# A change to a kernel

A Trainium2 kernel in raw Bass. Each change is traced through the code before it is run; then its result is given, and at the end why.

## The inputs

From the reference program:

~~~python
D_MODEL = 1024
BATCH = 1
SEQ = 512
DEPTH = 2
MIX_WIDTH = 2 * D_MODEL
HEAD_DIM = 64
BLOCK = 128
SWA_HEADS = (MIX_WIDTH // 4) // HEAD_DIM
SWA_KV_HEADS = SWA_HEADS // 4
SWA_WINDOW = 128
FOX_HEADS = (MIX_WIDTH // 4) // HEAD_DIM
SSM_HEAD_DIM = 64
SSM_HEADS = (MIX_WIDTH // 2) // SSM_HEAD_DIM
SSM_GROUPS = 2
SSM_STATE = 128
SSM_CONV = 4
SSM_CHUNK = 128
MEM_TOKENS = 256
MEM_HEADS = 4
MEM_HEAD_DIM = D_MODEL // MEM_HEADS
ROPE_THETA = 10000.0
EPS = 1e-6
NEG_INF = -1e30
SWA_W = SWA_HEADS * HEAD_DIM
SWA_KV_W = SWA_KV_HEADS * HEAD_DIM
FOX_W = FOX_HEADS * HEAD_DIM
SSM_W = SSM_HEADS * SSM_HEAD_DIM
SSM_BC_W = SSM_GROUPS * SSM_STATE
SSM_CONV_W = SSM_W + 2 * SSM_BC_W
IN_SPLITS = (SWA_W, SWA_KV_W, SWA_KV_W, SWA_W,
             FOX_W, FOX_W, FOX_W, FOX_HEADS, FOX_W,
             SSM_W, SSM_CONV_W, SSM_HEADS)
IN_W = SWA_W + 2 * SWA_KV_W + SWA_W + 4 * FOX_W + FOX_HEADS + SSM_W + SSM_CONV_W + SSM_HEADS
GRID_W = 64
CTX_LEN = 256
NA_HEADS = 6
def setup_inputs(seed=0):
    out = dict(first_inputs(seed))
    for name, value in second_inputs(seed + 1).items():
        if name != "x":
            out[name + "_2"] = value
    return out
def setup_inputs(seed=0):
    import zlib
    import numpy as np
    out = dict(_drawn_inputs(seed))
    spreads = {}
    factors = {'swa_sinks': 8.0,
     'ssm_norm_w': 2.934,
     'norm_xq_w': 8.0,
     'norm_mem_w': 8.0,
     'ctx_2': 2.879,
     'na_q_norm_2': 8.0,
     'na_k_norm_2': 8.0,
     'na_rpb_2': 6.704,
     'hg_norm_2': 2.961}
    for name, (base, spread) in spreads.items():
        noise = np.random.default_rng([zlib.crc32(name.encode()), seed]).standard_normal(out[name].shape)
        drawn = base * np.exp(spread * noise) if base else spread * noise
        out[name] = jnp.asarray(drawn.astype(out[name].dtype))
    for name, factor in factors.items():
        out[name] = (out[name] * factor).astype(out[name].dtype)
    return out
~~~

## The kernel

This version passes the check below. Parts that the changes do not touch are left out, as marked.

~~~python
import concourse.bass as bass
from concourse import mybir
from contextlib import ExitStack
import numpy as np
P = 128
D_MODEL, SEQ, DEPTH, MEM, CTX = 1024, 512, 2, 256, 256
KT = D_MODEL // P
ALL = SEQ + CTX
HD = 64
EPS = 1e-6
NEG = -1e30
GRID, NA_COLS, RPB_ROWS = 64, 16, 15
# ... lines 13 to 16 left out
C_IDENT, C_ONES, C_HEADS, C_ROT1, C_ROT2 = 0, 128, 256, 384, 512
# ... lines 18 to 24 left out
N_CONST = C_TOKEN + ALL // P
# ... lines 26 to 35 left out
def build(nc, names, out):
    f32 = mybir.dt.float32
    ALU, ACT, AX = mybir.AluOpType, mybir.ActivationFunctionType, mybir.AxisListType
    T = SEQ
    ctx = ExitStack()
    with ctx:
# ... lines 42 to 51 left out
        const = sb("const", N_CONST)
# ... lines 53 to 57 left out
        cond = sb("cond", 256)
# ... lines 59 to 67 left out
        banks = [ctx.enter_context(nc.psum_tensor(f"bank{i}", [P, 512], f32)) for i in range(6)]
# ... lines 69 to 77 left out
        def sem(name):
            return ctx.enter_context(nc.semaphore(name))
# ... lines 80 to 100 left out
        forget_in = [sem(f"forget_in{n}") for n in range(2)]
        swa_done = sem("swa_done")
        zeros_stored = sem("zeros_stored")
        rows_scaled = sem("rows_scaled")
        rows_added = sem("rows_added")
# ... lines 106 to 111 stand in the diff
        differences_ready = sem("differences_ready")
        key_exp_ready = sem("key_exp_ready")
        level_exp = sem("level_exp")
        scaled_by_pool = sem("scaled_by_pool")
        top_full = sem("top_full")
# ... lines 117 to 124 left out
        full_for_act, full_for_dve = sem("full_for_act"), sem("full_for_dve")
        freed_by_act, freed_by_dve = sem("freed_by_act"), sem("freed_by_dve")
# ... lines 127 to 132 left out
        operand_ready = sem("operand_ready")
# ... lines 134 to 136 left out
        act_input = sem("act_input")
        act_output = sem("act_output")
# ... lines 139 to 176 left out
        class Engine:
            def __init__(self, eng, step):
                self.eng, self.step, self.done, self.awaited = eng, step, {}, {}
            def nth(self, s):
                self.awaited[s.name] = self.awaited.get(s.name, 0) + 1
                return self.awaited[s.name]
# ... lines 183 to 185 left out
            def link(self, ins, s=None, wait=True):
                s = s or self.step
                self.done[s.name] = self.done.get(s.name, 0) + 1
                ins.then_inc(s, 1)
                if wait:
                    self.eng.wait_ge(s, self.done[s.name])
# ... lines 192 to 274 left out
        def _(sp):
# ... lines 276 to 278 left out
            sp.dma_start(const[:, 0:C_LEVEL], names["consts"][:, 0:C_LEVEL]).then_inc(first_consts_in, 16)
# ... lines 280 to 283 left out
            for blk, l, phase in ORDER:
# ... lines 285 to 288 left out
                for n in range(UNITS[phase]):
                    if phase == "na" and n == 6:
# ... lines 291 to 293 left out
                        sp.dma_start(work[:, RPB_AT:RPB_AT + RPB_WIDTH], names["bias"][l]).then_inc(table_in, 16)
                    if unit == RING:
                        sp.dma_start(const[:, C_LEVEL:N_CONST], names["consts"][:, C_LEVEL:N_CONST]).then_inc(rest_in, 16)
# ... lines 297 to 309 left out
            for f in range(KT):
                sp.wait_ge(result_ready, f + 1)
                sp.dma_start(out[f * P:(f + 1) * P, :], x[:, f, 0:T]).then_inc(out_done, 16)
            sp.wait_ge(out_done, 16 * KT)
        def par1(l, at, n=1, rows=slice(0, P)):
            return par[rows, l * N_PAR1 + at:l * N_PAR1 + at + n]
# ... lines 316 to 322 stand in the diff
        prev = h_sb[:, 0:3072].rearrange("p (c n) -> p c n", c=3)
        xs_dec = h_sb[:, 3072:4096].rearrange("p (r n) -> p r n", r=2)
        e_off = h_sb[:, 4096:5120].rearrange("p (r n) -> p r n", r=2)
        diff = h_sb[:, 5120:6144].rearrange("p (r n) -> p r n", r=2)
        m_dec = [prob[:, n * T:(n + 1) * T] for n in range(3)] + [levels_sb[:, 0:T]]
        c_off = [probT[:, n * T:(n + 1) * T] for n in range(3)] + [levels_sb[:, T:2 * T]]
        cbm = cpad[:, 0:1024].rearrange("p (g n) -> p g n", g=2)
        gates = flat(11264, T)
        quarter_sums = flat(12288, ALL)
        acs = flat(11776, T)
        gtmp = flat(12288, T)
        tok = small[:, 0:192]
        w_st, chunk_decay = small[:, 192:256], small[:, 256:320]
        a_neg = small[FD, 320:321]
# ... lines 337 to 346 left out
        SPANS = (slice(0, T), slice(T, ALL))
# ... lines 348 to 490 left out
        def pe_second(pe, me, claim, freed, all_read, mm, weights, project, project_tokens, quarter_squares, add_quarters, attention, unit):
            def project2(b, src, reader="act", fresh=False, parts=range(2)):
# ... lines 493 to 495 left out
                for s in parts:
# ... lines 497 to 502 left out
                    ins.then_inc(full_for_act if reader == "act" else full_for_dve, 1)
            def tokens2(b, src, grid=None):
# ... lines 505 to 507 left out
                for j in range(6):
# ... lines 509 to 514 left out
                    if j in (3, 5):
                        ins.then_inc(full_for_act, 1)
# ... lines 517 to 523 left out
            def tile_ready():
                pe.wait_ge(operand_ready, me.nth(operand_ready))
            def hgrn(l):
                hn = head_norm_at(l)
                def head_sums():
                    pe.wait_ge(squares_ready, me.nth(squares_ready))
                    for s in parts_of(l):
                        claim(6 + s, "act")
                        mm(banks[6 + s][:, 0:(T, CTX)[s]], cst(C_HEADS), hn[:, SPANS[s]], True,
                           True).then_inc(full_for_act, 1)
                def turn_keys(i):
                    pe.wait_ge(key_exp_ready, 6 * l + i + 1)
                    for s in range(2):
# ... lines 537 to 542 left out
                        ins.then_inc(full_for_act, 1)
# ... lines 544 to 576 left out
                def outputs(i, ci, made):
# ... lines 578 to 599 left out
                    if d == 1 and ci == N_CH - 1:
                        ins.then_inc(full_for_act, 1)
# ... lines 602 to 636 left out
            def out2(l, head_sums):
# ... lines 638 to 650 left out
                pe.wait_ge(operand_ready, me.nth(operand_ready))
# ... lines 652 to 664 left out
            def experts(both):
                n_tok = 6 if both else 4
                w = weights()
                for s in range(1 + both):
# ... lines 669 to 675 left out
                    ins.then_inc(full_for_act, 1)
                parts_read = freed["act"]
                def turn_tokens(groups):
                    for n in groups:
# ... lines 680 to 684 left out
                        ins.then_inc(full_for_act, 1)
# ... lines 686 to 692 left out
                pe.wait_ge(operand_ready, me.nth(operand_ready))
# ... lines 694 to 701 left out
                pe.wait_ge(operand_ready, me.nth(operand_ready))
# ... lines 703 to 709 left out
                def slot_tokens():
                    pe.wait_ge(one_hot_ready, me.nth(one_hot_ready))
# ... lines 712 to 718 left out
                def turn_rows():
                    at["rows"] = at.get("rows", 0) + 1
                    for n in range(2 * (2 + both)):
# ... lines 722 to 728 left out
                        ins.then_inc(full_for_act, 1)
                    return freed["act"]
                def transpose_one_hots(q):
                    for n in [*(n for n, _ in spread_of(both, q)), *[2] * both]:
# ... lines 733 to 736 left out
                        ins.then_inc(full_for_act, 1)
# ... lines 738 to 747 left out
                def expert_pass(what, operand, rounds, reader, between=None):
                    base = first_bank[what]
                    groups = slot_groups(both)
                    for r in range(rounds):
                        w = []
                        for g, (bank, wide, members) in enumerate(groups):
# ... lines 754 to 766 left out
                            if r == rounds - 1:
                                ins.then_inc(full_for_act if reader == "act" else full_for_dve, 1)
# ... lines 769 to 781 left out
                def transpose_hidden():
                    for n, (m, _, _) in enumerate(slot_groups(both)):
                        pe.wait_ge(operand_ready, me.nth(operand_ready))
# ... lines 785 to 788 left out
                        ins.then_inc(full_for_act, 1)
# ... lines 790 to 845 left out
            def second_layer(l):
                norms()
                def head_sum(n):
                    pe.wait_ge(squares_ready, me.nth(squares_ready))
                    for s in head_parts(l, n):
                        claim(4 + s, "act")
                        mm(banks[4 + s][:, 0:(T, CTX)[s]], cst(C_HEADS), head_sq[n][:, SPANS[s]], True,
                           True).then_inc(full_for_act, 1)
                def rotation(n):
                    pe.wait_ge(head_ready, me.nth(head_ready))
# ... lines 856 to 886 left out
                pe.wait_ge(operand_ready, me.nth(operand_ready))
# ... lines 888 to 901 left out
        def act_second(act, me, A, bank_full, evacuate, squares, quarters, deviations, logs, attention):
            def await_input():
                act.wait_ge(act_input, me.nth(act_input))
            def norms(l, shift, both=True, fresh=True):
# ... lines 906 to 917 left out
                for s in range(1 + both):
                    for k in range(KT):
# ... lines 920 to 924 left out
                        else:
                            me.link(A(o, o, ACT.Identity, bias=modc(l, shift, k, s)), operand_ready, wait=False)
# ... lines 927 to 934 left out
            def gate_logs(d):
# ... lines 936 to 944 left out
                me.link(A(e, e, ACT.Ln, bias=1.0), act_output, wait=False)
            def gate_keys(d):
                for n in range(3):
# ... lines 948 to 951 left out
                    me.link(A(e, e, ACT.Ln, bias=1.0), act_output, wait=False)
            def difference(i):
                if i == 0:
                    await_input()
                else:
                    act.wait_ge(differences_ready, me.nth(differences_ready))
            def key_exponentials(i):
# ... lines 959 to 961 left out
                for c in range(N_CH):
                    cs = slice(c * P, (c + 1) * P)
                    me.link(A(k_exp[:, cs], keys_log[:, cs], ACT.Exp, bias=ends[:, c:c + 1], scale=-1.0),
                            key_exp_ready if c == N_CH - 1 else None, wait=False)
            def key_tile(l, i):
                p, d = PASSES[i]
                w = slice(0, width(l))
                me.link(A(key_tiles[i % 2][:, w], hg_z[:, 3 * d + p, w], ACT.Exp), wait=False)
# ... lines 970 to 980 left out
            def hgrn(l):
                w, hn = slice(0, width(l)), head_norm_at(l)
                def pair_out():
                    bank_full()
                    for s in parts_of(l):
                        me.link(A(acc_o[:, SPANS[s]], banks[4 + s][:, 0:(T, CTX)[s]], ACT.Copy), freed_by_act,
                                wait=s == parts_of(l)[-1])
                    me.link(A(hn[:, w], acc_o[:, w], ACT.Square), squares_ready, wait=False)
# ... lines 989 to 998 left out
                def top_out(i, ci):
# ... lines 1000 to 1005 left out
                    for n, (_, m, early, late) in enumerate(blocks):
                        rows, cols = slice(early, early + m), slice(late, late + m)
# ... lines 1008 to 1035 left out
            def experts(both):
# ... lines 1037 to 1077 left out
                def down_out(q, half):
                    cols = slice(half * 512, half * 512 + 512)
# ... lines 1080 to 1097 left out
            def second_layer(l):
                logs()
                norms(l, 0, True, l == 0)
                def head_deviations(n):
                    w = slice(0, width(l) if n < 3 else ALL)
                    for s in head_parts(l, n):
                        bank_full()
                        me.link(A(head_sq[n][:, SPANS[s]], banks[4 + s][:, 0:(T, CTX)[s]], ACT.Ln, scale=1.0 / HD,
                                  bias=EPS), freed_by_act, wait=SPANS[s].stop == w.stop)
                    me.link(A(head_sq[n][:, w], head_sq[n][:, w], ACT.Exp, scale=-0.5), root_ready, wait=False)
                for n in range(9):
# ... lines 1109 to 1119 left out
                    if n < 4:
                        for k in (2 * n, 2 * n + 1):
                            me.link(A(by_rows(h_columns[:, k, :]), by_column(h[:, k, 0:T]), ACT.Copy),
                                    operand_ready if k == KT - 1 else None, wait=False)
# ... lines 1124 to 1156 left out
        def dve_second(dve, me, V, bank_full, await_, norm, attention):
            at = {}
            def modulated(which, both=True):
                for s in range(1 + both):
                    await_(root_ready)
                    for k in range(KT):
                        c = (which * KT + k) * 2 + s
                        me.link(V.scalar_tensor_tensor(out=h[:, k, SPANS[s]], in0=x[:, k, SPANS[s]],
                                                       scalar=mod_a[:, c:c + 1], in1=rstd[:, SPANS[s]], op0=ALU.mult,
                                                       op1=ALU.mult), act_input, wait=k == KT - 1)
# ... lines 1167 to 1176 left out
            def conv(l):
                z, at = conv_in, (1, T + 3)
                me.link(V.memset(z, 0.0))
                for n in range(6):
                    for s in parts_of(l):
                        bank = banks[7][:, 0:(T, CTX)[s]]
                        zz = z[:, at[s]:at[s] + (T, CTX)[s]]
                        await_(conv_full)
# ... lines 1185 to 1200 left out
            def head_norms(l):
                def head_norm(n):
                    await_(root_ready)
# ... lines 1204 to 1231 left out
            def gates(l):
# ... lines 1233 to 1237 left out
                await_(act_output)
# ... lines 1239 to 1246 left out
                for d in range(2):
                    if d:
                        await_(act_output)
# ... lines 1250 to 1254 left out
                    me.link(V.tensor_tensor(z, b[:, :, :], z, ALU.subtract), wait=False)
                    for n in range(3):
                        me.link(V.tensor_scalar(hg_tmp[(3 * d + n) % 4], b[:, n, :], lb[:, 3 * d + n:3 * d + n + 1], None,
                                                ALU.subtract), act_input, wait=False)
                    for n in range(3):
                        t = b[:, n, :]
                        await_(act_output)
# ... lines 1262 to 1270 left out
            def hgrn(l):
# ... lines 1272 to 1274 left out
                def level(i, n):
                    await_(act_output)
                    me.link(late_queries(V, l, i, n), scaled_ready if n == 6 else None, wait=False)
                def queries(i):
                    await_(act_output)
                    v = q_exp(l, i)[:, w]
                    me.link(V.tensor_tensor(v, v, hg_q[:, PASSES[i][0], w], ALU.mult), wait=False)
                def normed(p):
                    await_(root_ready)
# ... lines 1284 to 1288 left out
                for n in range(7):
                    me.link(level_difference(V, l, 0, n), act_input, wait=False)
# ... lines 1291 to 1293 left out
                for i, (p, d) in enumerate(PASSES):
                    if i < 2:
                        await_(sums_zeroed)
# ... lines 1297 to 1332 left out
            def choose(both):
# ... lines 1334 to 1341 left out
                await_(act_output)
# ... lines 1343 to 1382 left out
            def experts(l, both):
# ... lines 1384 to 1387 left out
                await_(one_hot_read)
# ... lines 1389 to 1399 left out
                for q in range(N_QUADS):
# ... lines 1401 to 1404 left out
                    for m, _, _ in slot_groups(both):
                        await_(act_output)
# ... lines 1407 to 1413 left out
                    if q + 1 < N_QUADS:
                        await_(one_hot_read)
# ... lines 1416 to 1454 left out
        def _(pool):
# ... lines 1456 to 1462 left out
            pool.wait_ge(zeros_stored, 16 * CHUNKS)
# ... lines 1464 to 1527 left out
        def _(pe):
# ... lines 1529 to 1533 left out
            full_sem = {"act": full_for_act, "dve": full_for_dve}
# ... lines 1535 to 1545 left out
            def mm(o, a, b, first, last):
                return nc.tensor.matmul(o, a, b, start=first, stop=last, skip_group_check=True)
            def weights(kt=KT):
                n = unit[0]
                unit[0] += 1
                slot, use, _ = places[n]
                pe.wait_ge(w_loaded[slot], 16 * use)
                return room(slot).rearrange("p (k n) -> p k n", k=kt)
            def project(b, rhs, n, reader="act", some=(0,), pieces=1, freer=None, fresh=False):
                if 0 in some:
                    claim(b, freer or reader)
                for piece in some:
                    w = weights()
                    for k in range(KT):
                        if fresh:
                            pe.wait_ge(operand_ready, me.nth(operand_ready))
# ... lines 1562 to 1576 left out
            def quarter_squares(b, tile, n):
                claim(b, "act")
                for k in range(KT):
                    if k % 2 == 0:
                        pe.wait_ge(squares_ready, me.nth(squares_ready))
                    at = slice(32 * (k % 4), 32 * (k % 4) + 32)
                    ins = mm(banks[b][at, 0:n], cst(C_ONES, 32), tile(k), k < 4, k >= 4)
                ins.then_inc(full_for_act, 1)
            def add_quarters(b, n, at=0):
                pe.wait_ge(quarters_ready, me.nth(quarters_ready))
                claim(b, None)
                mm(banks[b][:, 0:n], cst(C_ONES), quarter_sums[:, at:at + n], True, True).then_inc(full_for_act, 1)
            def in_pieces(n_units, per, rhs, lhs=None, token_major=()):
                for n in range(n_units):
# ... lines 1591 to 1593 left out
                    for piece in range(per):
# ... lines 1595 to 1606 left out
                        if piece == per - 1:
                            ins.then_inc(full_for_act, 1)
                            claim(b, "act")
                        yield
            def attention(units, scores_in, turned, beside=None, out_banks=(6, 7)):
# ... lines 1612 to 1614 left out
                for i in range(len(us) + 2):
# ... lines 1616 to 1632 left out
                    if 1 <= i <= len(us):
                        u = us[i - 1]
                        nb = u["nk"] // P
                        for c in range(0, 2 * nb, 4):
# ... lines 1637 to 1640 left out
                            for j in range(m):
                                s, kb = (c + j) // nb, (c + j) % nb
                                if kb == 0:
                                    pe.wait_ge(prob_ready, me.nth(prob_ready))
                                ins = nc.tensor.transpose(banks[b][:, j * P:(j + 1) * P],
                                                          scores_in(i - 1, s)[:, kb * P:(kb + 1) * P], ident)
                            ins.then_inc(full_for_act, 1)
# ... lines 1648 to 1671 left out
            def first_layer(l):
# ... lines 1673 to 1689 left out
                pe.wait_ge(operand_ready, me.nth(operand_ready))
                attention(swa_units(l), scores_in, turned, in_pieces(17, 2, hk, htok, range(9, 13)))
                all_read("act")
                pe.wait_ge(operand_ready, me.nth(operand_ready))
# ... lines 1694 to 1698 left out
                for c in range(CHUNKS):
                    cs = slice(c * P, (c + 1) * P)
# ... lines 1701 to 1705 left out
                pe.wait_ge(operand_ready, me.nth(operand_ready))
                for c in range(CHUNKS):
                    for g in range(2):
                        b = (2 * c + g) % 4
                        claim(b, "dve")
                        for j in range(4):
                            ins = nc.tensor.transpose(banks[b][:, j * P:(j + 1) * P],
                                                      xbc[:, 4 * g + j, c * P:(c + 1) * P], ident)
                        ins.then_inc(full_for_dve, 1)
                for g in range(2):
                    claim(g, "act")
                    for c in range(CHUNKS):
                        ins = nc.tensor.transpose(banks[g][:, c * P:(c + 1) * P],
                                                  xbc[:, 8 + g, c * P:(c + 1) * P], ident)
                    ins.then_inc(full_for_act, 1)
                for g in range(2):
                    b = (0, 3)[g]
                    claim(b, "dve")
                    for c in range(CHUNKS):
                        cs = slice(c * P, (c + 1) * P)
                        ins = mm(banks[b][:, cs], xbc[:, 8 + g, cs], xbc[:, 10 + g, cs], True, True)
                    ins.then_inc(full_for_dve, 1)
                all_read("act")
                for c in range(CHUNKS - 1):
                    for g in range(2):
                        pe.wait_ge(operand_ready, me.nth(operand_ready))
                        claim(1 + g, "dve")
                        mm(banks[1 + g][:, :], b_tok[:, g * CHUNKS + c, :], xs_dec[:, (2 * c + g) % 2, :],
                           True, True).then_inc(full_for_dve, 1)
# ... lines 1735 to 1756 stand in the diff
                def add_mod_rows(q):
                    for _ in range(4):
                        pe.wait_ge(mod_rows_ready, me.nth(mod_rows_ready))
                    for j in range(4):
# ... lines 1761 to 1776 stand in the diff
                        for earlier in range(1 + (c > 0)):
                            for hh in (2 * t, 2 * t + 1):
                                rows = slice(hh % 2 * 64, hh % 2 * 64 + 64)
                                cs, hs = slice(c * P, (c + 1) * P), slice(hh * 64, hh * 64 + 64)
                                if earlier:
                                    ins = mm(banks[b][rows, cs], prev[:, c - 1, hs], c_off[hh % 4][:, cs], False, True)
                                else:
                                    ins = mm(banks[b][rows, cs], xs_tok[:, c, hs], m_dec[hh % 4][:, cs], True, c == 0)
# ... lines 1785 to 1794 left out
                pe.wait_ge(mod_rows_ready, me.nth(mod_rows_ready))
# ... lines 1796 to 1817 left out
                pe.wait_ge(operand_ready, me.nth(operand_ready))
# ... lines 1819 to 1825 left out
        def _(act):
            me = Engine(act, act_step)
            A = nc.scalar.activation
            def bank_full():
                act.wait_ge(full_for_act, me.nth(full_for_act))
# ... lines 1831 to 1835 left out
            def squares(dst, src, n=KT, fresh=False, loading=False):
                for k in range(0, n, 2):
                    if loading:
                        act.wait_ge(x_in[k // 2], 16)
                    if fresh:
                        act.wait_ge(act_input, me.nth(act_input))
# ... lines 1842 to 1846 left out
            def deviations(b, o, copies):
                bank_full()
                me.link(A(o, banks[b][:, 0:o.shape[-1]], ACT.Ln, scale=1.0 / (D_MODEL * copies), bias=EPS))
                me.link(A(o, o, ACT.Exp, scale=-0.5), root_ready, wait=False)
            def attention(units, scores_in, turned, project_out=None, n_beside=0, per=1):
                us = list(units)
                turn = 0
                for i in range(len(us) + 1):
                    if i < len(us):
                        u = us[i]
                        for s, sub in enumerate(u["subs"]):
                            act.wait_ge(max_ready, me.nth(max_ready))
# ... lines 1859 to 1877 left out
            def fox_inputs(l, n):
                bank = banks[2 + n % 2]
                if n == 0:
# ... lines 1881 to 1885 left out
                    me.link(A(gtmp[0:72, :], gtmp[0:72, :], ACT.Ln, bias=1.0), act_output, wait=False)
# ... lines 1887 to 1895 left out
            def first_layer(l):
# ... lines 1897 to 1913 left out
                if l == 0:
                    act.wait_ge(zeros_stored, 16 * CHUNKS)
                attention(fox_units(l), scores_in, turned,
                          lambda n: evacuate(y[:, 8 + n, :], banks[2 + n % 2][:, :], ACT.Silu), 8, 2)
                def convolved(n):
                    act.wait_ge(act_input, me.nth(act_input))
                    me.link(A(xbc[:, n, :], prob[:, n % 2 * ALL:n % 2 * ALL + T], ACT.Silu,
                              bias=par1(l, A_CONVB + n)), act_output, wait=False)
                for n in range(12):
                    bank_full()
                    if n == 0:
                        act.wait_ge(act_input, me.nth(act_input))
# ... lines 1926 to 1931 left out
                    evacuate(b_tok[:, g * 4:g * 4 + 4, :], banks[g][:, :].rearrange("p (c n) -> p c n", c=4))
                act.wait_ge(act_input, me.nth(act_input))
                me.link(A(small[:, 192:320], small[:, 192:320], ACT.Exp), act_output, wait=False)
                def mod_rows_out(t):
                    for g in mod_groups_of(t):
# ... lines 1937 to 1949 stand in the diff
                me.notify(mod_rows_ready)
                act.wait_ge(act_input, me.nth(act_input))
                logs()
                squares(h[:, :, 0:T], y[:, 8:16, :])
                quarters(6, T)
# ... lines 1955 to 1962 left out
                for n in range(8):
                    if n == 1:
                        deviations(5, rstd[:, 0:T], 32)
                    evacuate(tiles(6144, 2, D_MODEL)[:, :, n * P:(n + 1) * P],
                             banks[n % 4][:, 0:MEM].rearrange("p (j n) -> p j n", j=2))
                for n in range(8):
                    evacuate(flat(n * T, T), banks[n % 4][:, :], scale=(D_MODEL // 4) ** -0.5)
# ... lines 1970 to 1974 left out
        def _(dve):
            me = Engine(dve, dve_step)
            V = nc.vector
            def bank_full():
                dve.wait_ge(full_for_dve, me.nth(full_for_dve))
            def await_(s):
                dve.wait_ge(s, me.nth(s))
            def norm(dst, src, weight, r, ready=operand_ready):
                await_(root_ready)
                for k in range(KT):
                    me.link(V.scalar_tensor_tensor(out=dst[:, k, :], in0=src[:, k, :], scalar=weight(k),
                                                   in1=rstd[:, r], op0=ALU.mult, op1=ALU.mult),
                            ready if ready is operand_ready or k % 2 else None, wait=k == KT - 1)
            def attention(units, scores_in, between=None, beside=None, beside_at=(), out_banks=(6, 7)):
# ... lines 1989 to 1991 left out
                for i in range(len(us) + 2):
# ... lines 1993 to 1995 left out
                    if i < len(us):
# ... lines 1997 to 2026 left out
                        await_(exp_ready)
                        await_(exp_ready)
# ... lines 2029 to 2052 left out
            def first_layer(l):
# ... lines 2054 to 2068 left out
                def decays():
                    await_(act_output)
                    rows = slice(0, 8)
                    me.link(V.scalar_tensor_tensor(out=gates[rows, :], in0=gates[rows, :], scalar=0.0, in1=gtmp[rows, :],
                                                   op0=ALU.min, op1=ALU.subtract))
# ... lines 2074 to 2077 left out
                    me.link(V.scalar_tensor_tensor(out=gates[FD, :], in0=gates[FD, :], scalar=0.0, in1=gtmp[FD, :],
                                                   op0=ALU.max, op1=ALU.add))
                    me.link(V.tensor_scalar(a_neg, a_neg, -1.0, None, ALU.mult))
                    me.link(V.tensor_scalar(gtmp[FD, :], gates[FD, :], a_neg, None, ALU.mult))
                    yield
                    for n in range(CHUNKS):
                        cs = slice(n * P, (n + 1) * P)
                        me.link(V.tensor_tensor_scan(acs[FD, cs], gtmp[FD, cs], gtmp[FD, cs], 0.0, ALU.add, ALU.bypass))
# ... lines 2086 to 2091 stand in the diff
                me.notify(act_input)
                for n in range(12):
                    await_(raw_ready)
                    if n >= 2:
                        await_(act_output)
                    acc = prob[:, n % 2 * ALL:n % 2 * ALL + T]
                    at = n % 2 * (T + 4)
                    me.link(V.tensor_scalar(acc, cpad[:, at:at + T], par1(l, A_CONV + 4 * n), None, ALU.mult))
                    for j in range(1, 4):
                        me.link(V.scalar_tensor_tensor(out=acc, in0=cpad[:, at + j:at + j + T],
                                                       scalar=par1(l, A_CONV + 4 * n + j), in1=acc,
                                                       op0=ALU.mult, op1=ALU.add), wait=j < 3,
                                s=act_input if j == 3 else None)
                await_(act_output)
                await_(act_output)
                me.notify(operand_ready)
                bank_full()
                me.link(V.tensor_copy(tok, banks[4][:, 0:192]), freed_by_dve)
                me.link(V.tensor_tensor(w_st, tok[:, 128:192], tok[:, 64:128], ALU.subtract))
                me.link(V.tensor_copy(chunk_decay, tok[:, 128:192]), act_input, wait=False)
                def per_head(v, c, g):
                    s = v[:, c * 16 + g * 8:c * 16 + g * 8 + 8]
                    return s.rearrange("p (e a) -> p e a", a=1).to_broadcast([P, 8, HD])
                def by_head(v):
                    return v.rearrange("p (e d) -> p e d", e=8)
                for c in range(CHUNKS):
                    for g in range(2):
                        bank_full()
                        me.link(V.tensor_tensor(by_head(xs_tok[:, c, g * T:(g + 1) * T]), by_head(banks[(2 * c + g) % 4][:, :]),
                                                per_head(tok, c, g), ALU.mult), freed_by_dve, wait=False)
                lower = cst(C_LOWER).rearrange("p (a n) -> p a n", a=1).to_broadcast([P, 4, P])
                for g in range(2):
                    bank_full()
                    me.link(V.tensor_tensor(cbm[:, g, :].rearrange("p (c n) -> p c n", c=4),
                                            banks[(0, 3)[g]][:, :].rearrange("p (c n) -> p c n", c=4), lower,
# ... lines 2127 to 2132 stand in the diff
                                            per_head(w_st, c, g), ALU.mult), operand_ready, wait=False)
                decayed(0)
                decayed(1)
                for n in range(6):
                    c, g = n // 2, n % 2
                    bank_full()
# ... lines 2139 to 2143 left out
                                                per_head(chunk_decay, c, g), ALU.mult))
                        me.link(V.tensor_tensor(s, s, banks[1 + g][:, :], ALU.add), freed_by_dve)
                    if n + 2 < 6:
                        decayed(n + 2)
                def pair_out(t):
                    bank_full()
# ... lines 2150 to 2169 stand in the diff
                bank_full()
                by_unit = banks[4][:, :].rearrange("p (n j r) -> p j n r", n=4, j=4)
                for q in range(3):
                    me.link(V.tensor_tensor(modv[l][:, 32 * q:32 * q + 32].rearrange("p (j n s) -> p j n s", j=4, n=4),
                                            by_unit[:, :, :, 2 * q:2 * q + 2],
                                            par2(l, B_MOD + 16 * q, 16).rearrange("p (j n s) -> p j n s", j=4, n=4).to_broadcast(
                                                [P, 4, 4, 2]), ALU.add), freed_by_dve if q == 2 else None)
                def added(n):
                    bank_full()
                    me.link(V.tensor_tensor(x[:, n, 0:T], x[:, n, 0:T], banks[n % 4][:, :], ALU.add), freed_by_dve)
                    if n % 2:
                        me.notify(act_input)
# ... lines 2182 to 2189 left out
                me.notify(operand_ready)
# ... lines 2191 to 2199 left out
            dve_second(dve, me, V, bank_full, await_, norm, attention)
        stack.close()
def constants():
# ... lines 2203 to 2208 left out
    half = HD // 2
# ... lines 2210 to 2244 left out
def second_tables():
    f = np.float32
    half, quarter = HD // 2, HD // 4
# ... lines 2248 to 2259 left out
def parameters(a):
    out = np.zeros((P, DEPTH * (N_PAR1 + N_PAR2)), np.float32)
    for l in range(DEPTH):
# ... lines 2263 to 2267 left out
        p[:, A_CONV:A_CONV + 48] = a["conv_w"][l].reshape(4, 12, P).transpose(2, 1, 0).reshape(P, 48)
# ... lines 2269 to 2281 left out
        p[:, B_QN] = np.tile(a["na_q_norm_2"][l], 2)
        p[:, B_KN] = np.tile(a["na_k_norm_2"][l], 2)
        p[:, B_HGN] = np.tile(a["hg_norm_2"][l], 2)
        p[:, B_LB:B_LB + 12] = a["hg_lb_logits_2"].reshape(12, P).T
        p[:, B_CONV:B_CONV + 6] = a["conv_w_2"][l].reshape(3, 2, P).transpose(2, 1, 0).reshape(P, 6)
# ... lines 2287 to 2292 stand in the diff
def first_stream(a, l):
    w = a["w_in"][l]
    at = np.cumsum([0, 512, 128, 128, 512, 512, 512, 512, 8, 512, 1024, 1536, 16])
    q_a, k_a, v_a, g_a, q_b, k_b, v_b, f_b, g_b, z, xbc, dt = (w[:, at[i]:at[i + 1]] for i in range(12))
    def paired(m):
        return m.reshape(-1, 2, 4, HD).transpose(0, 2, 1, 3).reshape(-1, 512)
    narrow = np.zeros((D_MODEL, P), w.dtype)
    narrow[:, 0:8] = f_b
    narrow[:, 32:48] = dt
    narrow[:, 64:72] = f_b
    wo = a["w_out"][l].copy()
# ... lines 2304 to 2310 stand in the diff
    q, k, v, hq, hf, hb, hi, hgate, b, c, u = (w[:, at[i]:at[i + 1]] for i in range(11))
    out = [units_of(np.concatenate([q, k, v, *(m[:, t * P:(t + 1) * P] for t in range(2) for m in (c, u, b)), hf, hb, hq, hi, hgate], axis=1)),
           units_of(a["w_out_2"][l])]
# ... lines 2314 to 2321 stand in the diff
        of = [shape(a[name][l, 4 * q + e]) for e in range(4)]
        return [of[e][r:r + 1] for r in range(4) for e in range(4)]
    n_quads = N_EXPERTS // 4
    out += quad("w_exp_gate_2", 0, in_rows)
    for q in range(n_quads):
        out += quad("w_exp_up_2", q, in_rows)
        if q + 1 < n_quads:
            out += quad("w_exp_gate_2", q + 1, in_rows)
        out += quad("w_exp_down_2", q, in_columns)
    return out
def bias_windows(rpb):
    rows = np.arange(SEQ // GRID)
    heads = []
    for hh in range(NA_HEADS):
# ... lines 2336 to 2346 left out
    return np.concatenate(heads, axis=1).astype(np.float32)
# ... lines 2348 to 2375 left out
~~~

## The check

Each version is built for the chip and then run in the instruction-level simulator with its race detector on. The run must end, and the outputs must be finite and agree with the reference within bounds. A version can fail by a data race, a semaphore race, a deadlock, NaN or inf, wrong values, a read of memory that it has not written, or a refusal by the build. The simulator fills memory that was never written with NaN and refuses most reads of bytes that still belong to an earlier tile. The race detector takes semaphore waits and drains, with what follows from them, as order. Queue order serves between TensorE's matmuls and transposes, except in the row-tile case below; on another engine it does not order a compute instruction's write after an earlier compute instruction's read, whatever the distance. It also counts as data races, when nothing orders them, two engines on one PSUM bank and 32-partition quadrant, reads included; two matmuls from different row tiles of one tiling mode into one bank and quadrant; and two Pool instructions in which different Q7 cores both read or both write the same 16 partitions, the cores being counted from each operand's start partition. A wait on an engine's compute instruction covers its earlier compute instructions. Most reads of SBUF or PSUM bytes last written under another tensor's name are refused, padding included.

## Change 1, to the kernel above

~~~diff
--- before.py
+++ after.py
@@ -106,6 +106,7 @@
         sums_in = sem("sums_in")
         quarters_ready = sem("quarters_ready")
         one_hot_read = sem("one_hot_read")
+        spread_read = sem("spread_read")
         scaled_ready = sem("scaled_ready")
         gates_ready = sem("gates_ready")
         inputs_read = sem("inputs_read")
@@ -316,7 +317,7 @@
         def par2(l, at, n=1, rows=slice(0, P)):
             base = DEPTH * N_PAR1 + l * N_PAR2
             return par[rows, base + at:base + at + n]
-        FD, CHUNKS, HEADS = slice(32, 48), SEQ // P, 16
+        FD, FD2, CHUNKS, HEADS = slice(32, 48), slice(96, 112), SEQ // P, 16
         SUM_BANKS = (0, 1, 6)
         xbc = tiles(0, 12, T)
         xs_tok, b_tok = tiles(6144, CHUNKS, D_MODEL), tiles(10240, 8, P)
@@ -1735,22 +1736,22 @@
                 def broadcast_sums(hh):
                     if hh >= HEADS:
                         return
-                    b = SUM_BANKS[hh % 3]
+                    b, rows = SUM_BANKS[hh % 3], (FD, FD2)[hh % 2]
                     claim(b, None)
-                    one = const[FD, C_IDENT + 32 + hh:C_IDENT + 33 + hh]
-                    mm(banks[b][:, :], one.to_broadcast([16, P]), acs[FD, :], True, True).then_inc(full_for_act, 1)
+                    one = const[rows, C_IDENT + rows.start + hh:C_IDENT + rows.start + hh + 1]
+                    mm(banks[b][:, :], one.to_broadcast([16, P]), acs[rows, :], True, True).then_inc(full_for_act, 1)
                 def mod_unit(n):
                     if n % 16 == 3 and n > 16:
                         add_mod_rows(n // 16 - 1)
                     b = 2 + n // 4 % 2
                     if n % 4 == 0:
                         claim(b, "act")
-                    w = weights()
-                    for k in range(KT):
+                    w = weights(2)
+                    for j in range(2):
+                        k = n % 4 * 2 + j
                         g = slice(32 * (k % 4), 32 * (k % 4) + 32)
-                        ins = mm(banks[b][g, n % 4 * P:(n % 4 + 1) * P], cond[:, 32 * k:32 * k + 32], w[:, k, :],
-                                 k < 4, k >= 4)
-                        if k == 0:
+                        ins = mm(banks[b][g, :], cond[:, 32 * k:32 * k + 32], w[:, j, :], k < 4, k >= 4)
+                        if j == 0:
                             ins.then_inc(w_turn, 1)
                     if n % 4 == 3:
                         ins.then_inc(full_for_act, 1)
@@ -1761,16 +1762,18 @@
                         ins = mm(banks[7][32 * j:32 * j + 32, :], cst(C_PICK + 4 - 2 * q, 32), mod_rows[j], q == 0, q == 2)
                     if q == 2:
                         ins.then_inc(full_for_act, 1)
-                for hh in range(3):
+                for hh in range(2):
                     broadcast_sums(hh)
                 pe.wait_ge(cond_ready, me.nth(cond_ready))
                 claim(7, "act")
                 for t in range(HEADS // 2):
                     for n in range(PER_PAIR):
                         mod_unit(PER_PAIR * t + n)
+                    pe.wait_ge(spread_read, HEADS * l + 2 * t + 1)
+                    for half in range(2):
+                        broadcast_sums(2 * t + 2 + half)
                     for half in range(2):
                         pe.wait_ge(operand_ready, me.nth(operand_ready))
-                        broadcast_sums(2 * t + half + 3)
                     b = 4 + t % 2
                     claim(b, "dve")
                     for c in range(CHUNKS):
@@ -1937,13 +1940,21 @@
                         bank_full()
                         me.link(A(mod_rows[g % 4], banks[2 + g % 2][:, :], ACT.Copy), freed_by_act)
                         me.notify(mod_rows_ready)
-                for hh in range(HEADS):
-                    bank_full()
-                    me.link(A(e_off[:, hh % 2, :], banks[SUM_BANKS[hh % 3]][:, :], ACT.Exp), act_output, wait=False)
+                def spread_exponential(hh):
+                    if hh >= HEADS:
+                        return
                     if hh >= 2 and hh % 2 == 0:
                         mod_rows_out(hh // 2 - 1)
-                    act.wait_ge(act_input, me.nth(act_input))
-                    me.link(A(diff[:, hh % 2, :], diff[:, hh % 2, :], ACT.Exp), act_output, wait=False)
+                    bank_full()
+                    me.link(A(e_off[:, hh % 2, P:T], banks[SUM_BANKS[hh % 3]][:, P:T], ACT.Exp), act_output, wait=False)
+                spread_exponential(0)
+                for hh in range(HEADS):
+                    spread_exponential(hh + 1)
+                    act.wait_ge(spread_read, HEADS * l + hh + 1)
+                    for c in range(CHUNKS):
+                        v = diff[:, hh % 2, c * P:(c + 1) * P]
+                        me.link(A(v, v, ACT.Exp, bias=tok[:, c * 16 + hh:c * 16 + hh + 1]),
+                                act_output if c == CHUNKS - 1 else None, wait=False)
                 mod_rows_out(HEADS // 2 - 1)
                 bank_full()
                 me.link(A(mod_sums, banks[7][:, :], ACT.Copy), freed_by_act)
@@ -2086,6 +2097,7 @@
                 attention(swa_units(l), scores_in, decays())
                 me.notify(operand_ready)
                 me.notify(swa_done)
+                me.link(V.tensor_copy(acs[FD2, :], acs[FD, :]), wait=False)
                 attention(fox_units(l), scores_in)
                 for r in range(2):
                     me.link(V.memset(cpad[:, r * (T + 4):r * (T + 4) + 3], 0.0))
@@ -2127,6 +2139,7 @@
                                             ALU.mult), freed_by_dve)
                 await_(act_output)
                 dve.wait_ge(freed_by_dve, me.done["freed_by_dve"])
+                me.link(V.tensor_scalar(tok[:, 0:64], tok[:, 64:128], -1.0, None, ALU.mult), wait=False)
                 def decayed(n):
                     c, g = n // 2, n % 2
                     me.link(V.tensor_tensor(by_head(xs_dec[:, n % 2, :]), by_head(xs_tok[:, c, g * T:(g + 1) * T]),
@@ -2150,20 +2163,24 @@
                     me.link(V.scalar_tensor_tensor(out=gtmp, in0=xbc[:, t, :], scalar=par1(l, A_SKIP + t),
                                                    in1=banks[4 + t % 2][:, :], op0=ALU.mult, op1=ALU.add), freed_by_dve)
                     me.link(V.tensor_tensor(y[:, 8 + t, :], y[:, 8 + t, :], gtmp, ALU.mult))
-                for hh in range(HEADS):
-                    r, g = hh % 2, hh // 8
+                chunked = lambda v: v.rearrange("p (c n) -> p c n", c=CHUNKS)
+                acs_tok = lambda hh: tok[:, 64:128].rearrange("p (c e) -> p c e", c=CHUNKS)[:, :, hh:hh + 1].to_broadcast(
+                    [P, CHUNKS, P])
+                def decay_keyed(hh):
                     await_(act_output)
-                    for c in range(CHUNKS):
-                        cs = slice(c * P, (c + 1) * P)
-                        me.link(V.tensor_scalar(diff[:, r, cs], banks[SUM_BANKS[hh % 3]][:, cs],
-                                                tok[:, 64 + c * 16 + hh:65 + c * 16 + hh],
-                                                0.0, ALU.subtract, ALU.min), act_input if c == 3 else None, wait=False)
-                    await_(act_output)
-                    me.link(V.tensor_tensor(m_dec[hh % 4], diff[:, r, :], cbm[:, g, :], ALU.mult), wait=False)
-                    me.link(V.tensor_tensor(c_off[hh % 4], xbc[:, 10 + g, :], e_off[:, r, :], ALU.mult),
-                            operand_ready)
-                    if hh >= 3 and r:
-                        pair_out((hh - 3) // 2)
+                    me.link(V.tensor_tensor(m_dec[hh % 4], diff[:, hh % 2, :], cbm[:, hh // 8, :], ALU.mult), operand_ready)
+                for hh in range(HEADS + 1):
+                    if hh < HEADS:
+                        r, g = hh % 2, hh // 8
+                        await_(act_output)
+                        me.link(V.tensor_tensor(c_off[hh % 4][:, P:T], xbc[:, 10 + g, P:T], e_off[:, r, P:T], ALU.mult),
+                                wait=False)
+                        me.link(V.tensor_tensor(chunked(diff[:, r, :]), chunked(banks[SUM_BANKS[hh % 3]][:, :]), acs_tok(hh),
+                                                ALU.min), spread_read, wait=False)
+                    if hh:
+                        decay_keyed(hh - 1)
+                    if hh >= 4 and r == 0:
+                        pair_out(hh // 2 - 2)
                 pair_out(7)
                 me.notify(act_input)
                 norm(y[:, 8:16, :], y[:, 8:16, :], lambda k: par1(l, A_SSM + k), slice(0, T))
@@ -2287,6 +2304,8 @@
         p[:, B_COND:B_COND + 16:2] = columns(a["c_2"][0])
         p[:, B_COND + 1:B_COND + 16:2] = columns(a["c_ctx_2"])
     return out
+def in_rows(w):
+    return w.reshape(4, 2, P, 512).transpose(0, 2, 1, 3).reshape(4, P, 1024)
 def units_of(w):
     k, n = w.shape[0] // (KT * P), w.shape[1] // P
     return w.reshape(k, KT, P, n, P).transpose(3, 0, 2, 1, 4).reshape(n * k, P, KT * P)
@@ -2304,7 +2323,7 @@
     wo[0:512] = a["w_out"][l][0:512].reshape(2, 4, HD, -1).transpose(1, 0, 2, 3).reshape(512, -1)
     cols = np.concatenate([paired(q_a), k_a, v_a, paired(g_a), narrow, q_b, k_b, v_b, g_b, z, xbc], axis=1)
     out1 = units_of(wo)[[0, 2, 4, 6, 1, 3, 5, 7, 8, 9, 10, 11, 12, 13, 14, 15]]
-    return [units_of(cols), units_of(a["w_mod_2"][l]), out1] + [units_of(a[n][l]) for n in ("w_mk", "w_mv", "w_mq", "w_mo")]
+    return [units_of(cols), np.concatenate([in_rows(a["w_mod_2"][l][:, g:g + 512]) for g in range(0, 6 * D_MODEL, 512)]), out1] + [units_of(a[n][l]) for n in ("w_mk", "w_mv", "w_mq", "w_mo")]
 def second_stream(a, l):
     w = a["w_in_2"][l]
     at = np.cumsum([0] + [384] * 8 + [256] * 3)
@@ -2314,8 +2333,6 @@
     router = np.zeros((D_MODEL, P), w.dtype)
     router[:, 0:N_EXPERTS] = a["w_router_2"][l]
     out.append(units_of(router))
-    def in_rows(w):
-        return w.reshape(4, 2, P, 512).transpose(0, 2, 1, 3).reshape(4, P, 1024)
     def in_columns(w):
         return w.reshape(2, 2, P, 2, 512).transpose(3, 0, 2, 1, 4).reshape(4, P, 1024)
     def quad(name, q, shape):
~~~

### Trace

1. The diff, in order.
- A new semaphore, `spread_read`.
- `FD2 = slice(96, 112)` is added.
- `broadcast_sums` alternates rows 32..47 and 96..111 over banks 0, 1, 6.
- `mod_unit` takes `weights(2)` and two k values per unit, 512 columns wide, into banks 2 and 3.
- PE pre-broadcasts two heads instead of three, then waits `spread_read` once per pair and broadcasts two more.
- ACT gets `spread_exponential` (columns 128..511 only) and a biased Exp per chunk of `diff`.
- DVE copies `acs[FD]` to `acs[FD2]` and writes the negative of `tok[:,64:128]` into `tok[:,0:64]`.
- The DVE head loop now runs `HEADS + 1` trips, with `decay_keyed` and a changed `pair_out` condition.
- On the host, `in_rows` moves and `w_mod_2` is relaid.

2. Arithmetic of the decay. Before, `diff = min(row - tok, 0)` was followed by Exp. Now `diff = min(row, tok)` and Exp takes a bias of -tok. exp(min(a,b) - b) equals exp(min(a-b, 0)), so the value is kept. `tok[:,0:64]` was last read in the `xs_tok` loop, and the wait on `freed_by_dve` precedes the overwrite. ACT reads the bias after `spread_read`, a later DVE increment. Closed.

3. `FD2` rows. `const[96:112, C_IDENT+96+hh]` has its one in row 96+hh, which pairs with acs row 96+hh, the copy of row 32+hh. DVE writes that copy before the fox attention and `me.notify(act_input)`. PE reads it much later, behind further DVE increments. Both operands start at partition 96, a legal row tile. The two row tiles here, which both write all 128 partitions, must not share a bank at once: heads 0, 1, 2 use banks 0, 1, 6. Head 3 returns to bank 0 after PE waits `spread_read >= 1`, so head 0's matmul is finished. Head 2t+2 reuses the bank of head 2t-1 and head 2t+3 the bank of head 2t, both covered by the count 2t+1. Closed.

4. Does ACT still read a sum bank when PE refills it? DVE's increment for head hh follows its `await_(act_output)` for e(hh). ACT's order of increments is e0, e1, d0, e2, d1, ..., e15, d14, d15. DVE's waits are e0; e1, d0; e2, d1; ...; e15, d14; d15. They match one for one, and ACT's read is done before `spread_read`. ACT and DVE do not meet in one sum bank either, since e(hh+1) lies in another bank than head hh.

5. Order of `full_for_act`. PE posts head 0, head 1, the mod groups of pair 0, heads 2, 3, the groups of pair 1, and so on. ACT consumes e0, e1, `mod_rows_out(0)`, e2, e3, `mod_rows_out(1)`, e4. In the last trip `spread_exponential(16)` returns before `mod_rows_out`, and `mod_rows_out(7)` follows once, then bank 7. This agrees.

6. Mod units. Unit n%4 = 0..3 carries k = 0,1; 2,3; 4,5; 6,7. k < 4 starts and k >= 4 stops, in quadrants 0..3 twice, over 512 columns (one 2 KiB bank). `in_rows` gives four [128,1024] units of two k tiles each, and 12 groups make 48 units, as before. `add_mod_rows` waits on groups 0..3 at n=19 (t=3 if `PER_PAIR` is 6, whose line is left out). ACT reaches `mod_rows_out(2)` with head 6, which PE has already broadcast. No cycle appears.

7. Buffer reuse. At hh=4, `c_off[0]` is written before `pair_out(0)` of that trip. Could PE still be reading head 0's copy? The await for e4 rests on head 4's broadcast, issued by PE after pair 0's matmuls, and waiting on that instruction covers them. `m_dec[0]` is rewritten one trip later. `e_off` slot (hh+1)%2 is rewritten after ACT waited `spread_read` for hh-1, later than `c_off(hh-1)`. `diff[r]` is rewritten after `decay_keyed(hh-2)`, which waits. Columns 0..127 of `e_off` and `c_off` are not used, because `earlier` needs c > 0. Closed.

8. The `pair_out` calls. The code is `for hh in range(HEADS + 1): if hh < HEADS: r, g = hh % 2, hh // 8`, and at the end `if hh >= 4 and r == 0: pair_out(hh // 2 - 2)`. Trip 4: r=0, pair 0. Trip 6: pair 1. Trip 14: r=0, pair 5. Trip 15: r=1, none. Trip 16: is r 0? The assignment sits under `if hh < HEADS`, so r keeps 1 from trip 15, and `pair_out(6)` is skipped. `decay_keyed` does not assign r. After the loop comes `pair_out(7)`. The calls are 0..5 and 7: seven, against eight pairs that PE fills.

9. Consequence. PE posts `full_for_dve` for t=6 (bank 4) and then t=7 (bank 5). `pair_out(7)` calls `bank_full()`, whose nth count is the one that t=6 meets. It then reads `banks[4 + 7 % 2]`, bank 5, all 512 columns. PE's t=7 matmuls into bank 5 begin after the operand_ready of head 15, which DVE raised just before. Does anything order that read after them? DVE's preceding waits are d15, its own links and the count of t=6. None comes from pair 7's matmuls. The opposite order is absent too: PE's `claim(5, "dve")` at t=7 can only rest on frees already expected from earlier pairs. So a DVE read and TensorE writes meet in one bank on all quadrants with nothing between them. The Trainium skill's PSUM page calls such an overlap a collision, with wrong data for the reader.

10. Further effects. `y[:, 14, :]` never receives its product with the SSM output, which would be a wrong value. Every later `bank_full` on DVE is one count early, so the `banks[4]` read of `by_unit` waits only for pair 7's count. That shift adds more unordered bank reads. Missing frees might stall PE, but the body of `claim` is left out, and DVE also runs one count ahead, so a hang does not follow from printed lines.

11. Weighing. The sum-bank rotation, the semaphore counts and the arithmetic hold. The stale `r` in trip 16 drops one `pair_out`, on every schedule and in both layers. The first thing met is the unordered read of bank 5 against PE's pair-7 matmuls, ahead of the wrong values at the end. The forecast is a data race.

Verdict before the run: it fails with a data race (chance of passing: 4 in 100).

### Result

The version failed with a data race.

~~~text
PsumBankConflict: PSUM bank conflict (core 0): PE WRITE(bank5) and the earlier DVE READ(bank5) both use PSUM bank 5, partitions 0-31, and nothing orders them: the earlier instruction is DVE instruction #461 and engine PE is only synchronized with DVE instructions through #460.
Prior Instruction I-18987 : DVE TensorScalarPtr wait:S[full_for_dve]>=101 out=[dt.float32@work_set+12288:[[15872, 128], [1, 512]]] in=[dt.float32@work_set+3584:[[15872, 128], [1, 512]], dt.float32@par_set+99:[[438, 128], [1, 1]], dt.float32@bank5_set:[[512, 128], [1, 512]]] op0=AluOpType.mult reverse0=False op1=AluOpType.add reverse1=False apply_transpose=False is_tensor_scalar_addr=False is_scalar_tensor_tensor=True is_tensor_tensor_scan=False negate_second_output=False  update:S[freed_by_dve]++1
Current Instruction I-3676 :  PE Matmult wait:S[freed_by_dve]>=100 out=[dt.float32@bank5_set:[[512, 64], [1, 128]]] in=[dt.float32@work_set+13824:[[15872, 128], [1, 128]], dt.float32@work_set+7040:[[15872, 128], [1, 64]]] start_tensor_calc=True stop_tensor_calc=True tile_size=(128, 64) tile_position=(0, 0) 
~~~

## Trying a fix

Steps 8 and 9 found this fault. DVE #461 reads bank 5 and work_set+3584, `xbc[:, 7, :]`, so it is `pair_out(7)`. PE's source work_set+7040 is `xs_tok` chunk 0, head 14, its pair-7 start. The condition must test `hh`, which reaches 16.

~~~diff
--- before.py
+++ after.py
@@ -2180,5 +2180,5 @@
                     if hh:
                         decay_keyed(hh - 1)
-                    if hh >= 4 and r == 0:
+                    if hh >= 4 and hh % 2 == 0:
                         pair_out(hh // 2 - 2)
                 pair_out(7)
~~~

Trips 4, 6 to 16 now drain pairs 0 to 6, and `pair_out(7)` follows, so all eight fills meet their own wait and free. Bank 5's pair-5 free comes in trip 14, before PE needs it for pair 7, so no cycle arises. The remaining risk is a second fault hidden later, in the relaid modulation weights or the second layer; the printed counts and indices agree there. Chance of passing: 88 in 100.

The patched version passed the check.

The run confirms the patch: the check, race detector on, passes with the drain condition computed from `hh`, though the patched version was not run on a chip. It cures the fault by restoring the missing call, with the `bank_full()` wait and the free inside it, adds no new semaphore and gives up no part of the change. Moving the assignment of `r` out of the `if hh < HEADS` guard would serve as well.

## Why change 1 failed

The rule is that each of PE's eight pair fills needs its own `pair_out`, since `bank_full()` waits only for a count and the bank is chosen by the pair number. Before the change, every trip assigned `r`, and trips 3 to 15 drained pairs 0 to 6. The Trainium skill's PSUM page gives the collision that a chip reports as `PSUM_COLLISION`. By the code, plane 14 of `y` would be wrong there too.

The trace in hindsight. The forecast was right. Step 8 decided it by carrying `r` into trip 16 and counting seven calls, and step 9 followed the shifted count to bank 5. Checked: one detail is inexact. Step 10 puts every later DVE `bank_full` one count early, but the call is skipped in both layers and the counts accumulate, so after the second layer's trip 16 they are two early. The patched version keeps the lines that steps 2 to 7 closed, and its pass agrees with them. That includes step 7's case, since `pair_out(0)` still runs in trip 4 after `c_off[0]` is rewritten. Step 6 took `PER_PAIR` as 6 from a left-out line, and step 10 left a stall open because the body of `claim` is left out. With all eight calls made, step 10's further effects are absent from the patched version.

To carry over. When a loop gains a drain trip whose guard skips the assignment of a loop-derived variable, evaluate each later condition with the stale value. Then count the consumer calls against the producer's increments, because one skipped call shifts every later counted wait.
